# A change to a kernel

A Trainium2 kernel in raw Bass. Each change is traced through the code before it is run; then its result is given, and at the end why.

## The inputs

From the reference program:

~~~python
D_MODEL = 1024
BATCH = 1
SEQ = 128
DEPTH = 2
DEC_BATCH = 1
DEC_SEQ = 512
PAST_LEN = 128
GRID_W = 64
HEAD_DIM = 64
MLA_HEADS = 6
MLA_Q_LORA = 256
MLA_KV_LORA = 128
MLA_NOPE = 64
MLA_ROPE = 32
MLA_V = 64
NA_HEADS = 4
NA_WIN_ROWS = 8
NA_WIN_COLS = 16
GQA_HEADS = 6
GQA_KV_HEADS = 2
MIX_W = MLA_HEADS * MLA_V + NA_HEADS * HEAD_DIM + GQA_HEADS * HEAD_DIM
D_FF = -(-8 * D_MODEL // (3 * 256)) * 256
ROPE_THETA = 10000.0
Q_BLOCK = 128
EPS = 1e-6
NEG_INF = -1e30
OFF_CKV = MLA_Q_LORA
OFF_KROPE = OFF_CKV + MLA_KV_LORA
OFF_NA = OFF_KROPE + MLA_ROPE
OFF_GQA = OFF_NA + 3 * NA_HEADS * HEAD_DIM
OFF_GK = OFF_GQA + GQA_HEADS * HEAD_DIM
OFF_GV = OFF_GK + GQA_KV_HEADS * HEAD_DIM
IN_COLS = OFF_GV + GQA_KV_HEADS * HEAD_DIM
kernel_name = 'hybrid_mla_natten_gqa_diffusion_step'
~~~

The reference program's inputs, by name, type and shape:

~~~text
x_prompt: float32 [1, 128, 1024]
x_sample: float32 [1, 512, 1024]
cache_mla_ckv: float32 [1, 2, 128, 128]
cache_mla_krope: float32 [1, 2, 128, 32]
cache_na_k: float32 [1, 2, 128, 4, 64]
cache_na_v: float32 [1, 2, 128, 4, 64]
cache_gqa_k: float32 [1, 2, 128, 2, 64]
cache_gqa_v: float32 [1, 2, 128, 2, 64]
c: float32 [1, 1024]
c_ctx: float32 [1024]
w_ada: float32 [2, 1024, 6144]
b_ada: float32 [2, 6144]
norm_mix_g: float32 [2, 1024]
norm_ffn_g: float32 [2, 1024]
w_in: float32 [2, 1024, 1824]
mla_q_norm_g: float32 [2, 256]
mla_kv_norm_g: float32 [2, 128]
w_q_up: float32 [2, 256, 576]
w_kv_up: float32 [2, 128, 768]
na_rpb: float32 [2, 4, 15, 31]
gqa_q_norm_g: float32 [2, 64]
gqa_k_norm_g: float32 [2, 64]
w_out: float32 [2, 1024, 1024]
w_gate: float32 [2, 1024, 2816]
w_up: float32 [2, 1024, 2816]
w_down: float32 [2, 2816, 1024]
final_norm_g: float32 [1024]
~~~

## The kernel

This version passes the check below. Parts that the changes do not touch are left out, as marked.

~~~python
from contextlib import ExitStack
import concourse.bass as bass
from concourse import mybir
F32 = mybir.dt.float32
F32R = mybir.dt.float32r
ALU = mybir.AluOpType
ACT = mybir.ActivationFunctionType
AX = mybir.AxisListType
P = 128
DM = 1024
KD = DM // P
LAT, CTX, T = 512, 128, 640
HALF = T // 2
NT = T // P
DEPTH = 2
# ... lines 16 to 19 left out
G_V = OFF_G + 512
OFF_NA = G_V + 128
NA_Q, NA_K, NA_V = OFF_NA, OFF_NA + 256, OFF_NA + 512
# ... lines 23 to 27 left out
FB = 2816 // 256
# ... lines 29 to 33 left out
GATE = list(range(40, NADA))
REST = list(range(ADA1, GATE[0]))
# ... lines 36 to 41 stand in the diff
WIN = 713
MLA_SCALE = 96.0 ** -0.5
HD_SCALE = 0.125
HEADS = [("na", h) for h in range(4)] + [("mla", h) for h in range(6)] + [("gqa", h) for h in range(6)]
PAIR_TILE = [3, 4, 0, 1, 2, 5, 6, 7]
NH = len(HEADS)
NP = NH // 2
# ... lines 49 to 51 left out
NA_OFF = [0, 256, 640, 1024]
NA_COLS = 1280
BIAS_COLS = NA_COLS + 2 * P
BIAS_OFF = [0, 384, 768, 1280]
# ... lines 56 to 87 left out
        at = {3: [0, 2, 5, 7]}.get(g, [0, 6, 8, 9] if g >= 9 else [0, 5, 7, 8]) if g % 2 else [0, 2, 4, 6, 8, 9]
# ... lines 89 to 117 left out
    order = [("BM", 0)]
# ... lines 119 to 141 left out
MISC_AT = {s: n for n, s in enumerate(MISC)}
# ... lines 143 to 161 left out
def build(nc, a, out):
    ctx = ExitStack()
    with ctx:
        def sem(name):
            return ctx.enter_context(nc.semaphore(name))
        def sb(name, shape, dt=F32, scope=ctx):
            return scope.enter_context(nc.sbuf_tensor(name, shape, dt))
        x = sb("x", [P, KD, T])
        s0 = ExitStack()
# ... lines 171 to 176 stand in the diff
        rstd = sb("rstd", [P, T])
# ... lines 178 to 208 left out
        s1.close()
# ... lines 210 to 216 stand in the diff
        sq = sb("sq", [P, 2, T], F32, s2)
        ada_w1 = sb("ada_w1", [P, RING1 - RING2, DM], F32, s2)
# ... lines 219 to 230 left out
        wo = sb("wo", [P, 2, 2, KD, P], F32R, s3)
# ... lines 232 to 255 left out
        Q = sb("Q", [P, 2, 2, T], F32R)
# ... lines 257 to 259 left out
        V = sb("V", [P, 2, 2, 6, 192], F32R)
# ... lines 261 to 265 left out
        ps = ctx.enter_context(nc.psum_tensor("ps", [P, 8, 512], F32))
# ... lines 267 to 293 left out
        h_hi = sem("h_hi")
        h_ready = sem("h_ready")
# ... lines 296 to 347 left out
        y_ps = sem("y_ps")
        x_done = sem("x_done")
        gw_in = sem("gw_in")
        dw_in = sem("dw_in")
        gw_hi = sem("gw_hi")
        gate_ready = sem("gate_ready")
        up_ready = sem("up_ready")
        dw_hi = sem("dw_hi")
        dw_ready = sem("dw_ready")
        gu_ps = sem("gu_ps")
        sl_ready = sem("sl_ready")
# ... lines 359 to 364 stand in the diff
        act_own = sem("act_own")
# ... lines 366 to 370 left out
        XD = KD + FB * KD
# ... lines 372 to 425 left out
        def norm_unit(po, l, u):
# ... lines 427 to 432 left out
            else:
# ... lines 434 to 441 stand in the diff
                if before:
                    m, u = before[-1]
                    sp.wait_ge(dots, 2 * dot_at(m, u) + 2)
                sp.dma_start(dst, a["w_adaT"][l, t * P:(t + 1) * P, :]).then_inc(arrived, 16)
# ... lines 446 to 450 left out
            for l in range(DEPTH):
# ... lines 452 to 513 left out
                for o in range(KD):
# ... lines 515 to 518 left out
                    if o == 1:
                        sp.wait_ge(o_ready, l * 2 * NP + 2 * NP)
                        if l + 1 < DEPTH:
# ... lines 522 to 528 stand in the diff
                    if l == 0 and o >= 3:
                        for t in GATE[2:4] if o == 3 else GATE[o:o + 1]:
                            ada_load(l, t)
                if l + 1 < DEPTH:
# ... lines 533 to 539 stand in the diff
                    sp.dma_start(gw_raw[:, 1], a["w_up"][l, :, b * 256:(b + 1) * 256].rearrange("(k p) n -> p k n", p=P)).then_inc(gw_in, 16)
                    sp.wait_ge(dw_ready, l * FB + b)
                    sp.dma_start(dw_raw[:], a["w_down"][l, b * 256:(b + 1) * 256, :].rearrange("(j p) n -> p j n", p=P)).then_inc(dw_in, 16)
# ... lines 543 to 552 left out
        def _(pe):
            def split_mm(dst, lh, ll, rh, rl, start, stop):
                pe.matmul(dst, lh, rh, start=start, stop=False, skip_group_check=True)
                pe.matmul(dst, lh, rl, start=False, stop=False, skip_group_check=True)
                return pe.matmul(dst, ll, rh, start=False, stop=stop, skip_group_check=True)
# ... lines 558 to 569 left out
            def keep_warm(bank, tile, count):
                for _ in range(count):
                    pe.matmul(ps[:, bank, 0:tile.shape[-1]], tile[:, 0:P], tile, start=True, stop=True, skip_group_check=True)
            def end_norm(n):
                pe.wait_ge(acc_pool, n // 2 * (POOLED - 1))
                pe.wait_ge(x_done, n // 2 * XD - 2)
                token_sums(n, rstd, True, False)
                for k in range(POOLED, KD):
                    pe.wait_ge(sq_ready, n * KD + k + 1)
                    m = token_sums(n, sq4[:, k % 4], False, k == KD - 1)
                m.then_inc(ss_done, 1)
                keep_warm(0, act[:, 0, 0, 0:512], 4)
                spread_rstd(n)
                if n < 2 * DEPTH:
                    pe.wait_ge(wi_ready, n // 2 * IC + 1)
                    keep_warm(5, wi[:, 0, 0, 0, :], 18)
            def keep_busy(bank, count):
# ... lines 587 to 684 left out
            for l in range(DEPTH):
# ... lines 686 to 845 left out
                for o in range(KD):
# ... lines 847 to 857 left out
                    m.then_inc(y_ps, 1)
                n = 2 * l + 1
# ... lines 860 to 880 stand in the diff
                            for hf_ in range(2):
# ... lines 882 to 888 stand in the diff
                        m.then_inc(gu_ps, 1)
                def ffn_block(b, first):
# ... lines 891 to 901 left out
                    def down(o, j, hf_):
                        cols = slice(hf_ * HALF, (hf_ + 1) * HALF)
                        return split_mm(ps[:, 2 * (o % 4) + hf_, 0:HALF], dw[:, 0, j, o * P:(o + 1) * P],
                                        dw[:, 1, j, o * P:(o + 1) * P], act[:, j, 0, cols], act[:, j, 1, cols],
                                        j == 0, j == 1)
# ... lines 907 to 919 left out
                    for o in range(3, KD):
                        if o >= 4:
                            pe.wait_ge(x_done, l * XD + 1 + KD + b * KD + o - 3)
                        for hf_ in range(2):
# ... lines 924 to 932 stand in the diff
            def square(n, x_first, k):
                sc.wait_ge(x_done, x_first + k)
                if n % 2:
                    if k >= 2:
                        sc.wait_ge(acc_dve, n // 2 * (KD - 2) + max(1, k - 2))
                    dst = sq[:, k % 2]
# ... lines 939 to 948 left out
            def rms(n):
                sc.wait_ge(ss_done, n + 1)
                sums = ps[:, NORM_BANK[n], 0:2 * NT].rearrange("p (t a) -> p t a", a=2)[:, :, 0]
                sc.activation(rms5[:], sums, ACT.Sqrt, scale=1.0 / DM, bias=eps[:]).then_inc(rms_ready, 1)
            def modulated(l, nrm):
                base = l * 2 * KD + nrm * KD
                own = (2 * l + nrm) * (KD - len(HF_DVE))
                sc.wait_ge(coef_done, l * 2 + nrm + 1)
                for k in range(KD):
# ... lines 958 to 964 stand in the diff
                    if k in HF_DVE:
                        i.then_inc(h_hi, 1)
                    else:
# ... lines 968 to 974 stand in the diff
                if g >= 2:
                    sc.wait_ge(s_ready, l * UNITS + 5 * (g - 1))
                if kind == "na":
                    sc.activation(K[:, kb, 0, LAT:640], kc_na[:, h, :], ACT.Copy).then_inc(kc_hi, 1)
# ... lines 979 to 1049 left out
            for l in range(DEPTH):
# ... lines 1051 to 1176 left out
                for o in range(1, KD):
# ... lines 1178 to 1182 left out
                    if o == 1 and l + 1 < DEPTH:
                        sc.wait_ge(cond_in, 32)
                        sc.activation(silu_f[:], silu_f[:], ACT.Silu).then_inc(silu_done, 1)
                        sc.activation(warm[:, 1:2], eps[:], ACT.Sqrt)
                def gw_split(b, j):
# ... lines 1188 to 1196 stand in the diff
                modulated(l, 1)
                sc.activation(warm[:, 0:1], eps[:], ACT.Silu)
                def ffn_block(b, last):
                    base = (l * FB + b) * 4
                    for j in range(2):
                        for hf_ in range(2):
                            sc.wait_ge(gu_ps, base * 2 + 4 * j + hf_ + 1)
                            sc.activation(sl[:, hf_], ps[:, 4 * j + hf_, 0:HALF], ACT.Silu).then_inc(sl_ready, 1)
                        if j == 0:
                            sc.wait_ge(dw_in, 16 * (l * FB + b) + 16)
                            sc.wait_ge(y_ps, l * XD + KD + b * KD)
                            sc.activation(dw[:, 0], dw_raw[:], ACT.Copy).then_inc(dw_hi, 1)
                        for hf_ in range(2):
                            sc.wait_ge(mm_ready, base + 2 * j + hf_ + 1)
                            sc.activation(act[:, j, 0, hf_ * HALF:(hf_ + 1) * HALF], mm[:, hf_], ACT.Copy).then_inc(act_hi, 1)
                        if not last:
                            if j == 0:
# ... lines 1214 to 1227 stand in the diff
        @block.vector
        def _(ve):
            def f(t):
                return t.bitcast(F32)
            def lo(dst, src, hi):
                return ve.tensor_tensor(dst, src, f(hi), ALU.subtract)
# ... lines 1234 to 1273 left out
            def modulated(l, nrm):
# ... lines 1275 to 1278 left out
                for k in range(KD + 1):
                    if k < KD:
# ... lines 1281 to 1283 left out
                        if k in HF_DVE:
                            ve.wait_ge(tn_ready, base + k + 1)
                            if k >= 2:
# ... lines 1287 to 1300 stand in the diff
                    s0 = c0 - hf_ * HALF
                    i = ve.scalar_tensor_tensor(out=x[:, o, c0:c1], in0=ps[:, banks + hf_, s0:s0 + c1 - c0],
# ... lines 1303 to 1369 left out
            for l in range(DEPTH):
# ... lines 1371 to 1513 left out
                def gate_lo(b, j):
                    cols = slice(j * P, (j + 1) * P)
                    ve.wait_ge(gw_hi, 4 * (l * FB + b) + 2 * j + 1)
                    lo(gw[:, 0, 1, :, cols], gw_raw[:, 0, :, cols], gw[:, 0, 0, :, cols]).then_inc(gate_ready, 1)
                def up_lo(b, j):
                    cols = slice(j * P, (j + 1) * P)
                    ve.wait_ge(gw_hi, 4 * (l * FB + b) + 2 * j + 2)
                    lo(gw[:, 1, 1, :, cols], gw_raw[:, 1, :, cols], gw[:, 1, 0, :, cols]).then_inc(up_ready, 1)
# ... lines 1522 to 1529 stand in the diff
                                     b_ada[:, 0, GATE[0]:NADA].unsqueeze(2).broadcast_to([P, KD, 2]), ALU.add)
# ... lines 1531 to 1538 stand in the diff
                    base = (l * FB + b) * 4
                    def gated(j, hf_):
                        ve.wait_ge(sl_ready, base + 2 * j + hf_ + 1)
                        ve.wait_ge(gu_ps, base * 2 + 4 * j + 2 + hf_ + 1)
                        ve.wait_ge(act_ready, base + (hf_ + 1 if j else 0) + 1)
                        ve.tensor_tensor(mm[:, hf_], sl[:, hf_], ps[:, 4 * j + 2 + hf_, 0:HALF], ALU.mult).then_inc(mm_ready, 1)
                    def act_lo(j, hf_):
                        ve.wait_ge(act_hi, base + 2 * j + hf_ + 1)
                        cols = slice(hf_ * HALF, (hf_ + 1) * HALF)
                        lo(act[:, j, 1, cols], mm[:, hf_], act[:, j, 0, cols]).then_inc(act_ready, 1)
                    ahead = AHEAD[b] if l + 1 < DEPTH else []
                    for j in range(2):
                        for t in ahead[2 * j:2 * j + 2] if b else ():
                            ada(l + 1, t)
                        gated(j, 0)
                        gated(j, 1)
                        act_lo(j, 0)
                        act_lo(j, 1)
                        if j == 0:
                            down_lo(b)
                        if not last:
                            gate_lo(b + 1, j)
                            up_lo(b + 1, j)
                    for o in range(KD):
# ... lines 1563 to 1570 stand in the diff
                    ada_bias(l + 1, ADA1, NADA)
                    coefs(l + 1, 1)
# ... lines 1573 to 1579 left out
        def _(po):
# ... lines 1581 to 1609 left out
            for l in range(DEPTH):
# ... lines 1611 to 1643 left out
                for s in SCHED:
# ... lines 1645 to 1680 left out
                    elif s[0] == "GR" and s[1] >= (0 if l == 0 else LATE_G):
# ... lines 1682 to 1684 left out
                            if t:
                                po.wait_ge(g_roped, l * 4 + t)
# ... lines 1687 to 1692 stand in the diff
    t = np.arange(LAT)
    col, row = (t // ROWS).astype(np.float32), (t % ROWS).astype(np.float32)
# ... lines 1695 to 1712 left out
    return rope, mask, np.eye(P, dtype=np.float32)
def kernel(**inputs):
# ... lines 1715 to 1719 left out
    xs = g["x_sample"][0].reshape(ROWS, GRID_W, DM).transpose(1, 0, 2).reshape(LAT, DM)
    rpb = np.pad(g["na_rpb"].transpose(0, 1, 3, 2), ((0, 0), (0, 0), (16, 16), (0, 0)))
# ... lines 1722 to 1728 stand in the diff
        "w_ada_first": g["w_ada"][0, :, :BY_PE * P].reshape(KD, P, BY_PE // 2, 2 * P).transpose(2, 1, 0, 3),
# ... lines 1730 to 1760 left out
~~~

## The check

Each version is built for the chip and then run in the instruction-level simulator with its race detector on. The run must end, and the outputs must be finite and agree with the reference within bounds. A version can fail by a data race, a semaphore race, a deadlock, NaN or inf, wrong values, a read of memory that it has not written, or a refusal by the build. The simulator fills memory that was never written with NaN and refuses most reads of bytes that still belong to an earlier tile. The race detector takes semaphore waits and drains, with what follows from them, as order. Queue order serves between TensorE's matmuls and transposes, except in the row-tile case below; on another engine it does not order a compute instruction's write after an earlier compute instruction's read, whatever the distance. It also counts as data races, when nothing orders them, two engines on one PSUM bank and 32-partition quadrant, reads included; two matmuls from different row tiles of one tiling mode into one bank and quadrant; and two Pool instructions in which different Q7 cores both read or both write the same 16 partitions, the cores being counted from each operand's start partition. A wait on an engine's compute instruction covers its earlier compute instructions. Most reads of SBUF or PSUM bytes last written under another tensor's name are refused, padding included.

## Change 1, to the kernel above

~~~diff
--- before.py
+++ after.py
@@ -36,6 +36,14 @@
 REST_AT = [0, 0, 5, 10, 15, 20, 24]
 AHEAD = [list(range(NADA * b // (FB - 1), NADA * (b + 1) // (FB - 1))) for b in range(FB - 1)] + [[]]
 HF_DVE = (0, 4, 7)
+SEVEN = {1: 0}
+QB = FB - 1
+A11, S3, S2, S1, A22, A12, S4 = range(7)
+PRODUCTS = [(0, A11, "B11", True), (1, S2, "t2", True), (2, S3, "T3", True), (3, S1, "t1", True),
+            (0, A12, "B21", False), (2, A22, "T4", False), (3, S4, "B22", False)]
+SPLITS = [slice(A11, A22 + 1, 4), slice(S3, S1 + 1, 2), slice(S2, S2 + 1), slice(A12, S4 + 1)]
+PIECES = [(1, 1), (0, 0), (1, 0), (0, 1)]
+DOWN_BANK = [4, 6, 0, 2]
 NORM_BANK = [5, 3, 1, 3, 1]
 POOLED = 5
 KEYS = 768
@@ -171,6 +179,14 @@
         pT3 = sb("pT3", [P, 2, 512], F32R, s0)
         still = sb("still", [P, 512], F32R, s0)
         s0.close()
+        s10 = ExitStack()
+        xlo = sb("xlo", [P, 512], F32R, s10)
+        xhi = sb("xhi", [P, 512], F32R, s10)
+        first_m = sb("first_m", [P, 3, HALF], F32, s10)
+        s10.close()
+        s11 = ExitStack()
+        xraw = sb("xraw", [P, 512], F32, s11)
+        s11.close()
         ada_w = sb("ada_w", [P, 2, DM])
         mod = sb("mod", [P, DEPTH, NADA, 2])
         coef = sb("coef", [P, 2, KD, 2])
@@ -210,7 +226,27 @@
         s7 = ExitStack()
         ada_n = sb("ada_n", [P, BY_PE // 2, KD, 2 * P], F32, s7)
         s7.close()
+        s12 = ExitStack()
+        hT_f = sb("hT_f", [P, KD, 2, T], F32, s12)
+        s12.close()
         hT = sb("hT", [P, KD, 2, T], F32R)
+        s13 = ExitStack()
+        hS1 = sb("hS1", [P, 4, 4, HALF], F32R, s13)
+        hS2 = sb("hS2", [P, 4, 4, HALF], F32R, s13)
+        act2 = sb("act2", [P, 2, 2, T], F32R, s13)
+        wlo = sb("wlo", [P, 14, 512], F32R, s13)
+        whi = sb("whi", [P, 14, 512], F32R, s13)
+        dlo = sb("dlo", [P, 2, DM], F32R, s13)
+        dhi = sb("dhi", [P, 2, DM], F32R, s13)
+        s13.close()
+        s14 = ExitStack()
+        hS1_f = sb("hS1_f", [P, 4, 4, HALF], F32, s14)
+        h_all = sb("h_all", [P, 4, 4, HALF], F32, s14)
+        sb("pad_act2", [P, 2, 2, T], F32, s14)
+        wraw = sb("wraw", [P, 14, 512], F32, s14)
+        sb("pad_whi", [P, 14, 512], F32, s14)
+        draw = sb("draw", [P, 2, DM], F32, s14)
+        s14.close()
         s2 = ExitStack()
         tn = sb("tn", [P, 2, T], F32, s2)
         hf = sb("hf", [P, 2, T], F32, s2)
@@ -359,6 +395,27 @@
         mm_ready = sem("mm_ready")
         act_hi = sem("act_hi")
         act_ready = sem("act_ready")
+        first_in = [sem(f"first_in{i}") for i in range(3)]
+        first_hi = sem("first_hi")
+        first_ready = sem("first_ready")
+        quarter_in = [sem(f"quarter_in{i}") for i in range(2)]
+        sum_in = [sem(f"sum_in{i}") for i in range(2)]
+        s4_done = [sem(f"s4_done{i}") for i in range(2)]
+        quarter_hi = [sem(f"quarter_hi{i}") for i in range(2)]
+        quarter_ready = [sem(f"quarter_ready{i}") for i in range(2)]
+        product_ps = [sem(f"product_ps{i}") for i in range(2)]
+        p1_out = [sem(f"p1_out{i}") for i in range(2)]
+        joined = [sem(f"joined{i}") for i in range(2)]
+        hs_raw = sem("hs_raw")
+        hs_hi = sem("hs_hi")
+        hs_ready = sem("hs_ready")
+        silu_ready = sem("silu_ready")
+        m_ready = sem("m_ready")
+        piece_hi = sem("piece_hi")
+        piece_ready = sem("piece_ready")
+        down_in = sem("down_in")
+        down_hi = sem("down_hi")
+        down_ready = sem("down_ready")
         dve_own = sem("dve_own")
         dots = sem("dots")
         pool_own = sem("pool_own")
@@ -434,8 +491,35 @@
                 t = probs[:, g % 2, i, :]
             po.wait_ge(rinv_ready, l * UNITS + u + 1)
             po.tensor_scalar(t, t, rinv[:, u:u + 1], 1.0, ALU.mult, ALU.mult).then_inc(p_ready, 1)
+        def flat(bank):
+            return ps[:, bank:bank + 2, :].rearrange("p a b -> p (a b)")
+        def h_of(l, nrm, k):
+            if nrm and l in SEVEN:
+                return h_all[:, k % 4, 2 * (k // 4):2 * (k // 4) + 2, :].rearrange("p a b -> p (a b)")
+            return hf[:, k % 2]
+        def first_slot(w, j, kh):
+            n = 4 * w + 2 * j + kh
+            return (xlo[:], xhi[:]) if n == 7 else (wlo[:, 7 + n], whi[:, 7 + n])
+        def first_piece(j, hf_):
+            n = 2 * j + hf_
+            return rstd[:, HALF:T] if n == 3 else first_m[:, n]
+        def temp(n):
+            return rstd[:, 0:HALF] if n == 8 else hT_f[:, n // 2, n % 2, HALF:T]
+        GATE_T, UP_T = {(0, 1): 0, (1, 1): 1, (1, 0): 2, (0, 0): 3, "U2": 8}, {(0, 1): 4, (1, 1): 5, (1, 0): 6, (0, 0): 7, "U2": 4}
         @block.sync
         def _(sp):
+            def quarters(l, m, b, after):
+                src = a["gate_q" if m == 0 else "up_q"][SEVEN[l], b]
+                s = 7 * m
+                if after:
+                    sp.wait_ge(product_ps[m], after + 3)
+                sp.dma_start(wraw[:, s + A11:s + S2 + 1], src[0].unsqueeze(1).broadcast_to([P, 3, 512])).then_inc(quarter_in[m], 16)
+                if after:
+                    sp.wait_ge(product_ps[m], after + 6)
+                sp.dma_start(wraw[:, s + S1:s + A22 + 1], src[3].unsqueeze(1).broadcast_to([P, 2, 512])).then_inc(quarter_in[m], 16)
+                sp.dma_start(wraw[:, s + A12], src[1]).then_inc(quarter_in[m], 16)
+            def down_load(l, b):
+                sp.dma_start(draw[:], a["w_down"][l, b * 256:(b + 1) * 256, :].rearrange("(j p) n -> p j n", p=P)).then_inc(down_in, 16)
             def ada_load(l, t):
                 dst, arrived, _, _ = ada_slot(l, t)
                 before = slot_users(l, t)
@@ -522,7 +606,14 @@
                             sp.dma_start(silu_f[:], a["cond"].unsqueeze(0).broadcast_to([P, 2, DM])).then_inc(cond_in, 16)
                             for t in GATE[:2]:
                                 ada_load(l, t)
-                    if o == 3:
+                    if o == 3 and l in SEVEN:
+                        gate, up = a["gate_q"][SEVEN[l], 0], a["up_q"][SEVEN[l], 0]
+                        sp.dma_start(wraw[:, 7:11], gate.rearrange("q p n -> p q n")).then_inc(first_in[0], 16)
+                        sp.dma_start(wraw[:, 11:14], up[0:3].rearrange("q p n -> p q n")).then_inc(first_in[1], 16)
+                        sp.dma_start(xraw[:], up[3]).then_inc(first_in[2], 16)
+                        quarters(l, 0, 1, 0)
+                        down_load(l, 0)
+                    elif o == 3:
                         sp.dma_start(gw_raw[:, 0], a["w_gate"][l, :, 0:256].rearrange("(k p) n -> p k n", p=P)).then_inc(gw_in, 16)
                         sp.dma_start(gw_raw[:, 1], a["w_up"][l, :, 0:256].rearrange("(k p) n -> p k n", p=P)).then_inc(gw_in, 16)
                         sp.dma_start(dw_raw[:], a["w_down"][l, 0:256, :].rearrange("(j p) n -> p j n", p=P)).then_inc(dw_in, 16)
@@ -533,7 +624,16 @@
                     sp.wait_ge(y_ps, l * XD + KD)
                     for t in AHEAD[0]:
                         ada_load(l + 1, t)
-                for b in range(1, FB):
+                for b in range(1, FB) if l in SEVEN else ():
+                    n = SEVEN[l] * QB + b - 1
+                    if b == 1:
+                        sp.wait_ge(gu_ps, l * FB * 8 + 8)
+                    quarters(l, 1, b, 7 * (n - 1) if b > 1 else 0)
+                    if b + 1 < FB:
+                        quarters(l, 0, b + 1, 7 * n)
+                    sp.wait_ge(y_ps, l * XD + KD + KD * b)
+                    down_load(l, b)
+                for b in () if l in SEVEN else range(1, FB):
                     sp.wait_ge(gate_ready, 2 * (l * FB + b))
                     sp.wait_ge(up_ready, 2 * (l * FB + b))
                     sp.dma_start(gw_raw[:, 0], a["w_gate"][l, :, b * 256:(b + 1) * 256].rearrange("(k p) n -> p k n", p=P)).then_inc(gw_in, 16)
@@ -860,21 +960,31 @@
                 pe.wait_ge(acc_dve, (l + 1) * (KD - 2))
                 pe.wait_ge(x_done, l * XD + KD)
                 token_sums(n, rstd, True, False)
-                keep_warm(2, wo[:, 1, 0, 0:4, :].rearrange("p a b -> p (a b)"), 4)
+                if l in SEVEN:
+                    pe.wait_ge(first_hi, 3 * SEVEN[l] + 1)
+                old = whi[:, 7] if l in SEVEN else wo[:, 1, 0, 0:4, :].rearrange("p a b -> p (a b)")
+                keep_warm(2, old, 4)
                 pe.wait_ge(sq_ready, n * KD + KD)
                 token_sums(n, sq[:, (KD - 1) % 2], False, True).then_inc(ss_done, 1)
-                keep_warm(2, wo[:, 1, 0, 0:4, :].rearrange("p a b -> p (a b)"), 4)
+                keep_warm(2, old, 4)
                 spread_rstd(n)
-                keep_warm(2, wo[:, 1, 0, 0:4, :].rearrange("p a b -> p (a b)"), 10)
+                keep_warm(2, old, 10)
                 def gate_up(j, w, hf_, k):
                     cols = slice(hf_ * HALF, (hf_ + 1) * HALF)
+                    if l in SEVEN:
+                        ll, lh = (v[:, k % 4 * P:(k % 4 + 1) * P] for v in first_slot(w, j, k // 4))
+                        return split_mm(ps[:, 4 * j + 2 * w + hf_, 0:HALF], lh, ll, hT[:, k, 0, cols], hT[:, k, 1, cols],
+                                        k == 0, k == KD - 1)
                     return split_mm(ps[:, 4 * j + 2 * w + hf_, 0:HALF], gw[:, w, 0, k, j * P:(j + 1) * P],
                                     gw[:, w, 1, k, j * P:(j + 1) * P], hT[:, k, 0, cols], hT[:, k, 1, cols],
                                     k == 0, k == KD - 1)
                 def first_gate_up():
                     pe.wait_ge(x_done, l * XD + 1 + KD)
-                    pe.wait_ge(gate_ready, 2 * l * FB + 2)
-                    pe.wait_ge(up_ready, 2 * l * FB + 1)
+                    if l in SEVEN:
+                        pe.wait_ge(first_ready, 3 * SEVEN[l] + 2)
+                    else:
+                        pe.wait_ge(gate_ready, 2 * l * FB + 2)
+                        pe.wait_ge(up_ready, 2 * l * FB + 1)
                     for k in range(KD):
                         pe.wait_ge(h_ready, l * 2 * KD + KD + k + 1)
                         for j, w in ((0, 0), (0, 1), (1, 0)):
@@ -882,7 +992,10 @@
                                 m = gate_up(j, w, hf_, k)
                                 if k == KD - 1:
                                     m.then_inc(gu_ps, 1)
-                    pe.wait_ge(up_ready, 2 * l * FB + 2)
+                    if l in SEVEN:
+                        pe.wait_ge(first_ready, 3 * SEVEN[l] + 3)
+                    else:
+                        pe.wait_ge(up_ready, 2 * l * FB + 2)
                     for hf_ in range(2):
                         for k in range(KD):
                             m = gate_up(1, 1, hf_, k)
@@ -924,9 +1037,81 @@
                             for j in range(2):
                                 m = down(o, j, hf_)
                         m.then_inc(y_ps, 1)
-                ffn_block(0, True)
-                with pe.Fori(1, FB) as b:
-                    ffn_block(b, False)
+                def moving(name, q, k):
+                    if name in ("B11", "B21", "B22"):
+                        c0 = HALF if name[2] == "2" else 0
+                        return hT[:, k + (4 if name[1] == "2" else 0), q, c0:c0 + HALF]
+                    if name in ("t1", "T3"):
+                        return hS1[:, k, (2 if name == "T3" else 0) + q]
+                    return hS2[:, k, q if name == "t2" else 3 - q]
+                def products(m, n):
+                    for i, (bank, slot, name, start) in enumerate(PRODUCTS):
+                        if i == 0:
+                            pe.wait_ge(quarter_ready[m], 4 * n + 1)
+                        elif i == 1:
+                            pe.wait_ge(quarter_ready[m], 4 * n + 3)
+                        elif i == 4:
+                            pe.wait_ge(quarter_ready[m], 4 * n + 4)
+                            pe.wait_ge(p1_out[m], n + 1)
+                        elif i == 5:
+                            pe.wait_ge(joined[m], 5 * n + 2)
+                        elif i == 6:
+                            pe.wait_ge(joined[m], 5 * n + 3)
+                        for k in range(4):
+                            cols = slice(k * P, (k + 1) * P)
+                            i_ = split_mm(ps[:, 4 * m + bank, 0:HALF], whi[:, 7 * m + slot, cols], wlo[:, 7 * m + slot, cols],
+                                          moving(name, 0, k), moving(name, 1, k), start and k == 0, k == 3)
+                        i_.then_inc(product_ps[m], 1)
+                def seven_down(b, last):
+                    n = SEVEN[l] * QB + b - 1
+                    def down(o, j, hf_):
+                        cols = slice(hf_ * HALF, (hf_ + 1) * HALF)
+                        c0 = 0 if hf_ else 512 - HALF
+                        return split_mm(ps[:, DOWN_BANK[o % 4] + hf_, c0:c0 + HALF], dhi[:, j, o * P:(o + 1) * P],
+                                        dlo[:, j, o * P:(o + 1) * P], act2[:, j, 0, cols], act2[:, j, 1, cols], j == 0, j == 1)
+                    pe.wait_ge(down_ready, SEVEN[l] * FB + b + 1)
+                    early = 0
+                    if last:
+                        pe.wait_ge(piece_ready, 4 * n + 3)
+                        early = 1
+                        for j in range(2):
+                            down(0, j, 0)
+                        pe.wait_ge(x_done, l * XD + 1 + KD + b * KD)
+                        pe.wait_ge(piece_ready, 4 * n + 4)
+                    elif isinstance(b, int) and b == 0:
+                        pe.wait_ge(act_ready, l * FB * 4 + 5)
+                    else:
+                        pe.wait_ge(piece_ready, 4 * n + 4)
+                    for o in range(KD):
+                        if o == 2 and not last:
+                            pe.wait_ge(silu_ready, 4 * n + 6)
+                        if o == 3 and not last:
+                            pe.wait_ge(joined[0], 5 * n + 10)
+                        if o >= 4:
+                            pe.wait_ge(x_done, l * XD + 1 + KD + b * KD + o - 3)
+                        for hf_ in range(early if o == 0 else 0, 2):
+                            for j in range(2):
+                                m = down(o, j, hf_)
+                        m.then_inc(y_ps, 1)
+                def seven_block(b, n, first):
+                    if not first:
+                        pe.wait_ge(x_done, l * XD + 1 + KD + (b - 1) * KD)
+                    products(0, n)
+                    seven_down(b - 1, False)
+                    pe.wait_ge(x_done, l * XD + 1 + KD + (b - 1) * KD + 6)
+                    products(1, n)
+                if l in SEVEN:
+                    first_gate_up()
+                    pe.wait_ge(mm_ready, l * FB * 4 + 2)
+                    pe.wait_ge(hs_ready, 2 * SEVEN[l] + 2)
+                    seven_block(1, SEVEN[l] * QB, True)
+                    with pe.Fori(2, FB) as b:
+                        seven_block(b, b + (SEVEN[l] * QB - 1), False)
+                    seven_down(FB - 1, True)
+                else:
+                    ffn_block(0, True)
+                    with pe.Fori(1, FB) as b:
+                        ffn_block(b, False)
                 end_norm(2 * l + 2)
         @block.scalar
         def _(sc):
@@ -958,7 +1143,8 @@
                     sc.wait_ge(tn_ready, base + k + 1)
                     if k not in HF_DVE and k >= 2:
                         sc.wait_ge(h_ready, base + k - 1)
-                    out = hT[:, k, 0] if k in HF_DVE else hf[:, k % 2]
+                    own_hf = h_of(l, nrm, k)
+                    out = hT[:, k, 0] if k in HF_DVE else own_hf
                     for q, (c0, c1) in enumerate(((0, LAT), (LAT, T))):
                         i = sc.activation(out[:, c0:c1], tn[:, k % 2, c0:c1], ACT.Identity,
                                           bias=mod[:, l, 24 * nrm + k, q:q + 1], scale=coef[:, nrm, k, q:q + 1])
@@ -968,7 +1154,7 @@
                         own += 1
                         i.then_inc(hf_act, 1)
                         sc.wait_ge(hf_act, own)
-                        sc.activation(hT[:, k, 0], hf[:, k % 2], ACT.Copy).then_inc(h_hi, 1)
+                        sc.activation(hT[:, k, 0], own_hf, ACT.Copy).then_inc(h_hi, 1)
             def cached_keys(l, g):
                 kind, h = HEADS[g]
                 gb, (kb, new_keys) = g % 2, key_slot(g)
@@ -1188,9 +1374,17 @@
                     cols = slice(j * P, (j + 1) * P)
                     for w in range(2):
                         sc.activation(gw[:, w, 0, :, cols], gw_raw[:, w, :, cols], ACT.Copy).then_inc(gw_hi, 1)
-                sc.wait_ge(gw_in, 32 * l * FB + 32)
-                gw_split(0, 0)
-                gw_split(0, 1)
+                if l in SEVEN:
+                    sc.wait_ge(first_in[0], 16 * SEVEN[l] + 16)
+                    sc.activation(whi[:, 7:11], wraw[:, 7:11], ACT.Copy).then_inc(first_hi, 1)
+                    sc.wait_ge(first_in[1], 16 * SEVEN[l] + 16)
+                    sc.activation(whi[:, 11:14], wraw[:, 11:14], ACT.Copy).then_inc(first_hi, 1)
+                    sc.wait_ge(first_in[2], 16 * SEVEN[l] + 16)
+                    sc.activation(xhi[:], xraw[:], ACT.Copy).then_inc(first_hi, 1)
+                else:
+                    sc.wait_ge(gw_in, 32 * l * FB + 32)
+                    gw_split(0, 0)
+                    gw_split(0, 1)
                 for k in range(5, KD):
                     square(2 * l + 1, l * XD + 2, k)
                 rms(2 * l + 1)
@@ -1214,14 +1408,97 @@
                                 sc.wait_ge(gw_in, 32 * (l * FB + b) + 64)
                             sc.wait_ge(gu_ps, base * 2 + 4 * j + 4)
                             gw_split(b + 1, j)
-                with sc.Fori(0, FB - 1) as b:
-                    ffn_block(b, False)
-                ffn_block(FB - 1, True)
+                def quarter_split(m, n, e):
+                    if e == 0:
+                        sc.wait_ge(quarter_in[m], 48 * n + 48)
+                    elif e < 3:
+                        sc.wait_ge(sum_in[m], 32 * n + 16 * e)
+                    else:
+                        sc.wait_ge(s4_done[m], n + 1)
+                    g = slice(SPLITS[e].start + 7 * m, SPLITS[e].stop + 7 * m, SPLITS[e].step)
+                    sc.activation(whi[:, g], wraw[:, g], ACT.Copy).then_inc(quarter_hi[m], 1)
+                def p1_copy(m, n):
+                    sc.wait_ge(product_ps[m], 7 * n + 1)
+                    sc.activation(temp((UP_T if m else GATE_T)["U2"]), ps[:, 4 * m, 0:HALF], ACT.Copy).then_inc(p1_out[m], 1)
+                def silu_of(n, e):
+                    dst = temp(GATE_T[PIECES[e]])
+                    if e == 1:
+                        sc.wait_ge(product_ps[0], 7 * n + 5)
+                        i = sc.activation(dst, ps[:, 0, 0:HALF], ACT.Silu)
+                    else:
+                        sc.wait_ge(joined[0], 5 * n + (3 if e == 0 else e + 2))
+                        i = sc.activation(dst, dst, ACT.Silu, scale=1.0 if e == 3 else -1.0)
+                    i.then_inc(silu_ready, 1)
+                def piece(n, e):
+                    j, hf_ = PIECES[e]
+                    sc.wait_ge(m_ready, 4 * n + e + 1)
+                    sc.activation(act2[:, j, 0, hf_ * HALF:(hf_ + 1) * HALF], temp(UP_T[j, hf_]), ACT.Copy).then_inc(piece_hi, 1)
+                def down_split(b):
+                    sc.wait_ge(down_in, 16 * (SEVEN[l] * FB + b) + 16)
+                    sc.activation(dhi[:], draw[:], ACT.Copy).then_inc(down_hi, 1)
+                def seven_block(b, n, first, last):
+                    if not first:
+                        sc.wait_ge(joined[0], 5 * n)
+                        sc.wait_ge(m_ready, 4 * n)
+                    p1_copy(0, n)
+                    quarter_split(1, n, 0)
+                    silu_of(n, 0)
+                    silu_of(n, 1)
+                    silu_of(n, 2)
+                    silu_of(n, 3)
+                    for e in range(1, 4):
+                        quarter_split(1, n, e)
+                    if not last:
+                        quarter_split(0, n + 1, 0)
+                    if not first:
+                        sc.wait_ge(piece_ready, 4 * n)
+                    p1_copy(1, n)
+                    if not last:
+                        quarter_split(0, n + 1, 1)
+                    piece(n, 0)
+                    piece(n, 1)
+                    if not last:
+                        quarter_split(0, n + 1, 2)
+                    piece(n, 2)
+                    piece(n, 3)
+                    if not last:
+                        quarter_split(0, n + 1, 3)
+                    down_split(b)
+                if l in SEVEN:
+                    n0, base = SEVEN[l] * QB, l * FB * 4
+                    down_split(0)
+                    quarter_split(0, n0, 0)
+                    sc.wait_ge(hs_raw, 2 * SEVEN[l] + 1)
+                    for c in (0, 2):
+                        i = sc.activation(hS1[:, :, c], hS1_f[:, :, c + 1], ACT.Copy)
+                    i.then_inc(hs_hi, 1)
+                    sc.wait_ge(hs_raw, 2 * SEVEN[l] + 2)
+                    for c in (0, 3):
+                        i = sc.activation(hS2[:, :, c], h_all[:, :, 1 if c == 0 else 2], ACT.Copy)
+                    i.then_inc(hs_hi, 1)
+                    for e in range(1, 4):
+                        quarter_split(0, n0, e)
+                    for j in range(2):
+                        for hf_ in range(2):
+                            sc.wait_ge(gu_ps, base * 2 + 4 * j + hf_ + 1)
+                            sc.activation(first_piece(j, hf_), ps[:, 4 * j + hf_, 0:HALF], ACT.Silu).then_inc(sl_ready, 1)
+                        for hf_ in range(2):
+                            sc.wait_ge(mm_ready, base + 2 * j + hf_ + 1)
+                            sc.activation(act2[:, j, 0, hf_ * HALF:(hf_ + 1) * HALF], first_piece(j, hf_), ACT.Copy).then_inc(act_hi, 1)
+                    seven_block(1, n0, True, False)
+                    with sc.Fori(2, FB - 1) as b:
+                        seven_block(b, b + (n0 - 1), False, False)
+                    seven_block(FB - 1, n0 + QB - 1, False, True)
+                else:
+                    with sc.Fori(0, FB - 1) as b:
+                        ffn_block(b, False)
+                    ffn_block(FB - 1, True)
                 sc.activation(warm[:, 0:1], eps[:], ACT.Sqrt)
                 if l + 1 < DEPTH:
                     sc.wait_ge(gu_ps, (l + 1) * FB * 8)
                     wi_split(l + 1, 0)
-                sc.wait_ge(act_ready, (l + 1) * FB * 4 + 1)
+                if l not in SEVEN:
+                    sc.wait_ge(act_ready, (l + 1) * FB * 4 + 1)
                 for k in range(KD):
                     square(2 * l + 2, (l + 1) * XD + 1 - KD + 1, k)
                 rms(2 * l + 2)
@@ -1287,14 +1564,14 @@
                                 ve.wait_ge(h_ready, base + k - 1)
                             own += 1
                             for q, (c0, c1) in enumerate(((0, LAT), (LAT, T))):
-                                i = ve.tensor_scalar(hf[:, k % 2, c0:c1], tn[:, k % 2, c0:c1], coef[:, nrm, k, q:q + 1],
+                                i = ve.tensor_scalar(h_of(l, nrm, k)[:, c0:c1], tn[:, k % 2, c0:c1], coef[:, nrm, k, q:q + 1],
                                                      mod[:, l, 24 * nrm + k, q:q + 1], ALU.mult, ALU.add)
                             i.then_inc(hf_dve, 1)
                     if k >= 1:
                         if k - 1 in HF_DVE:
                             ve.wait_ge(hf_dve, own - (1 if k in HF_DVE else 0))
                         ve.wait_ge(h_hi, base + k)
-                        lo(hT[:, k - 1, 1], hf[:, (k - 1) % 2], hT[:, k - 1, 0]).then_inc(h_ready, 1)
+                        lo(hT[:, k - 1, 1], h_of(l, nrm, k - 1), hT[:, k - 1, 0]).then_inc(h_ready, 1)
             def residual(l, y, o, banks, part):
                 ve.wait_ge(y_ps, y)
                 for hf_, c0, c1, q in ((0, 0, HALF, 0), (1, HALF, LAT, 0), (1, LAT, T, 1)):
@@ -1522,8 +1799,16 @@
                 def down_lo(b):
                     ve.wait_ge(dw_hi, l * FB + b + 1)
                     lo(dw[:, 1], dw_raw[:], dw[:, 0]).then_inc(dw_ready, 1)
-                gate_lo(0, 0)
-                gate_lo(0, 1)
+                def first_lo(e):
+                    ve.wait_ge(first_hi, 3 * SEVEN[l] + e + 1)
+                    g = (slice(7, 11), slice(11, 14))[e] if e < 2 else None
+                    dst, src, hi = (wlo[:, g], wraw[:, g], whi[:, g]) if e < 2 else (xlo[:], xraw[:], xhi[:])
+                    lo(dst, src, hi).then_inc(first_ready, 1)
+                if l in SEVEN:
+                    first_lo(0)
+                else:
+                    gate_lo(0, 0)
+                    gate_lo(0, 1)
                 if l == 0:
                     ve.wait_ge(dots, 2 * dot_at(0, NADA - 1) + 2)
                     ve.tensor_tensor(mod[:, 0, GATE[0]:NADA, :], mod[:, 0, GATE[0]:NADA, :],
@@ -1531,8 +1816,12 @@
                 add_square(l, 5)
                 add_square(l, 6)
                 residual(l, l * XD + KD, KD - 1, 2 + 2 * ((KD - 1) % 3), 2)
-                up_lo(0, 0)
-                up_lo(0, 1)
+                if l in SEVEN:
+                    first_lo(1)
+                    first_lo(2)
+                else:
+                    up_lo(0, 0)
+                    up_lo(0, 1)
                 inverse(2 * l + 1)
                 modulated(l, 1)
                 def ffn_block(b, last):
@@ -1563,8 +1852,152 @@
                         residual(l, l * XD + KD + b * KD + o + 1, o, 2 * (o % 4), 5)
                     for t in ahead[4:] if b else ahead:
                         ada(l + 1, t)
-                for b in range(FB):
-                    ffn_block(b, b == FB - 1)
+                def quarter_lo(m, n, e):
+                    ve.wait_ge(quarter_hi[m], 4 * n + e + 1)
+                    g = slice(SPLITS[e].start + 7 * m, SPLITS[e].stop + 7 * m, SPLITS[e].step)
+                    lo(wlo[:, g], wraw[:, g], whi[:, g]).then_inc(quarter_ready[m], 1)
+                def fourth_sum(m, n):
+                    ve.wait_ge(sum_in[m], 32 * n + 32)
+                    if n > SEVEN[l] * QB:
+                        ve.wait_ge(product_ps[m], 7 * n)
+                    elif m:
+                        ve.wait_ge(gu_ps, l * FB * 8 + 8)
+                    ve.tensor_tensor(wraw[:, 7 * m + S4], wraw[:, 7 * m + S2], wraw[:, 7 * m + A12], ALU.add).then_inc(s4_done[m], 1)
+                def join(m, n, e):
+                    at = UP_T if m else GATE_T
+                    u2 = temp(at["U2"])
+                    if e == 0:
+                        ve.wait_ge(p1_out[m], n + 1)
+                    ve.wait_ge(product_ps[m], 7 * n + (2, 3, 4, 6, 7)[e])
+                    if e in (1, 2):
+                        ve.wait_ge(joined[m], 5 * n + e)
+                    if e == 0:
+                        i = ve.tensor_tensor(u2, ps[:, 4 * m + 1, 0:HALF], u2, ALU.add)
+                    elif e == 1:
+                        i = ve.tensor_tensor(temp(at[1, 1]), ps[:, 4 * m + 2, 0:HALF], u2, ALU.add)
+                    elif e == 2:
+                        i = ve.tensor_tensor(temp(at[1, 1]), ps[:, 4 * m + 3, 0:HALF], temp(at[1, 1]), ALU.add)
+                    else:
+                        i = ve.tensor_tensor(temp(at[1, 0] if e == 3 else at[0, 1]), ps[:, 4 * m + (2 if e == 3 else 3), 0:HALF], u2, ALU.add)
+                    i.then_inc(joined[m], 1)
+                def gated_piece(n, e):
+                    t, u = temp(GATE_T[PIECES[e]]), temp(UP_T[PIECES[e]])
+                    ve.wait_ge(silu_ready, 4 * n + e + 1)
+                    if e == 1:
+                        ve.wait_ge(product_ps[1], 7 * n + 5)
+                        i = ve.tensor_tensor(u, t, ps[:, 4, 0:HALF], ALU.mult)
+                    else:
+                        ve.wait_ge(joined[1], 5 * n + (3 if e == 0 else e + 2))
+                        if e == 3:
+                            i = ve.tensor_tensor(u, t, u, ALU.mult)
+                        else:
+                            i = ve.scalar_tensor_tensor(out=u, in0=t, scalar=-1.0, in1=u, op0=ALU.mult, op1=ALU.mult)
+                    i.then_inc(m_ready, 1)
+                def piece_lo(n, e):
+                    j, hf_ = PIECES[e]
+                    cols = slice(hf_ * HALF, (hf_ + 1) * HALF)
+                    ve.wait_ge(piece_hi, 4 * n + e + 1)
+                    lo(act2[:, j, 1, cols], temp(UP_T[j, hf_]), act2[:, j, 0, cols]).then_inc(piece_ready, 1)
+                def seven_residual(b, o):
+                    ve.wait_ge(y_ps, l * XD + KD + b * KD + o + 1)
+                    y = flat(DOWN_BANK[o % 4])
+                    for c0, c1, q in ((0, LAT, 0), (LAT, T, 1)):
+                        i = ve.scalar_tensor_tensor(out=x[:, o, c0:c1], in0=y[:, 512 - HALF + c0:512 - HALF + c1],
+                                                    scalar=mod[:, l, 5 * KD + o, q:q + 1], in1=x[:, o, c0:c1],
+                                                    op0=ALU.mult, op1=ALU.add)
+                    i.then_inc(x_done, 1)
+                def down_part(b):
+                    ve.wait_ge(down_hi, SEVEN[l] * FB + b + 1)
+                    lo(dlo[:], draw[:], dhi[:]).then_inc(down_ready, 1)
+                def other_operands():
+                    B11, B12, B21, B22 = (h_all[:, :, c] for c in range(4))
+                    ve.wait_ge(h_ready, l * 2 * KD + 2 * KD)
+                    ve.tensor_tensor(hS1_f[:, :, 1], B11, B12, ALU.subtract).then_inc(dve_own, 1)
+                    ve.tensor_tensor(hS1_f[:, :, 3], B22, B12, ALU.subtract).then_inc(hs_raw, 1)
+                    ve.wait_ge(dve_own, DEPTH * NT + 2 * SEVEN[l] + 1)
+                    ve.wait_ge(hs_raw, 2 * SEVEN[l] + 1)
+                    ve.scalar_tensor_tensor(out=B12, in0=hS1_f[:, :, 1], scalar=-1.0, in1=B22, op0=ALU.mult,
+                                            op1=ALU.subtract).then_inc(dve_own, 1)
+                    ve.wait_ge(dve_own, DEPTH * NT + 2 * SEVEN[l] + 2)
+                    ve.scalar_tensor_tensor(out=B21, in0=B12, scalar=-1.0, in1=B21, op0=ALU.mult,
+                                            op1=ALU.subtract).then_inc(hs_raw, 1)
+                    ve.wait_ge(hs_hi, 2 * SEVEN[l] + 1)
+                    lo(hS1[:, :, 1::2], hS1_f[:, :, 1::2], hS1[:, :, 0::2]).then_inc(hs_ready, 1)
+                    ve.wait_ge(hs_hi, 2 * SEVEN[l] + 2)
+                    lo(hS2[:, :, 1:3], h_all[:, :, 1:3], hS2[:, :, 0::3]).then_inc(hs_ready, 1)
+                def seven_first():
+                    base, n0 = l * FB * 4, SEVEN[l] * QB
+                    other_operands()
+                    down_part(0)
+                    quarter_lo(0, n0, 0)
+                    quarter_lo(0, n0, 1)
+                    fourth_sum(0, n0)
+                    quarter_lo(0, n0, 2)
+                    quarter_lo(0, n0, 3)
+                    for j in range(2):
+                        for hf_ in range(2):
+                            ve.wait_ge(sl_ready, base + 2 * j + hf_ + 1)
+                            ve.wait_ge(gu_ps, base * 2 + 4 * j + 2 + hf_ + 1)
+                            ve.tensor_tensor(first_piece(j, hf_), first_piece(j, hf_), ps[:, 4 * j + 2 + hf_, 0:HALF],
+                                             ALU.mult).then_inc(mm_ready, 1)
+                        for hf_ in range(2):
+                            cols = slice(hf_ * HALF, (hf_ + 1) * HALF)
+                            ve.wait_ge(act_hi, base + 2 * j + hf_ + 1)
+                            lo(act2[:, j, 1, cols], first_piece(j, hf_), act2[:, j, 0, cols]).then_inc(act_ready, 1)
+                def seven_block(b, last):
+                    n = SEVEN[l] * QB + b - 1
+                    join(0, n, 0)
+                    quarter_lo(1, n, 0)
+                    join(0, n, 1)
+                    join(0, n, 2)
+                    if b > 1:
+                        down_part(b - 1)
+                    join(0, n, 3)
+                    join(0, n, 4)
+                    seven_residual(b - 1, 0)
+                    quarter_lo(1, n, 1)
+                    seven_residual(b - 1, 1)
+                    fourth_sum(1, n)
+                    seven_residual(b - 1, 2)
+                    quarter_lo(1, n, 2)
+                    seven_residual(b - 1, 3)
+                    quarter_lo(1, n, 3)
+                    seven_residual(b - 1, 4)
+                    if not last:
+                        quarter_lo(0, n + 1, 0)
+                    for o in range(5, KD):
+                        seven_residual(b - 1, o)
+                    join(1, n, 0)
+                    if not last:
+                        quarter_lo(0, n + 1, 1)
+                    join(1, n, 1)
+                    join(1, n, 2)
+                    gated_piece(n, 0)
+                    if not last:
+                        fourth_sum(0, n + 1)
+                    gated_piece(n, 1)
+                    piece_lo(n, 0)
+                    join(1, n, 3)
+                    gated_piece(n, 2)
+                    piece_lo(n, 1)
+                    if not last:
+                        quarter_lo(0, n + 1, 2)
+                    join(1, n, 4)
+                    gated_piece(n, 3)
+                    piece_lo(n, 2)
+                    piece_lo(n, 3)
+                    if not last:
+                        quarter_lo(0, n + 1, 3)
+                if l in SEVEN:
+                    seven_first()
+                    for b in range(1, FB):
+                        seven_block(b, b == FB - 1)
+                    down_part(FB - 1)
+                    for o in range(KD):
+                        seven_residual(FB - 1, o)
+                else:
+                    for b in range(FB):
+                        ffn_block(b, b == FB - 1)
                 if l + 1 < DEPTH:
                     ada_bias(l + 1, 0, ADA1)
                     coefs(l + 1, 0)
@@ -1687,6 +2120,17 @@
                         i = rotate_step(j, *g_turn(t, ztmp[:]))
                         if j == 3:
                             i.then_inc(g_roped, 1)
+                def sums(m, b):
+                    n = SEVEN[l] * QB + b - 1
+                    src = a["gate_q" if m == 0 else "up_q"][SEVEN[l], b]
+                    po.wait_ge(quarter_in[m], 48 * n + 48)
+                    po.dma_start(wraw[:, 7 * m + S3:7 * m + S1 + 1], src[2].unsqueeze(1).broadcast_to([P, 3, 512]),
+                                 accum_op=ALU.add).then_inc(sum_in[m], 16)
+                    po.wait_ge(sum_in[m], 32 * n + 16)
+                    po.dma_start(wraw[:, 7 * m + S2], src[3], accum_op=ALU.add).then_inc(sum_in[m], 16)
+                for b in range(1, FB) if l in SEVEN else ():
+                    sums(0, b)
+                    sums(1, b)
                 add_squares(l)
 def constants():
     import numpy as np
@@ -1722,7 +2166,12 @@
     rpb = rpb.reshape(DEPTH, 4, 63 * 15)[:, :, ::-1]
     w_in = np.concatenate([g["w_in"][:, :, :416], g["w_in"][:, :, 1184:], g["w_in"][:, :, 416:1184]], 2)
     feat = lambda v: v.reshape(*v.shape[:-1], -1, P)
+    seven = sorted(SEVEN)
+    def quarters(w):
+        w = w[seven].reshape(len(seven), 2, 4, P, FB, 2, P).transpose(0, 4, 5, 1, 3, 2, 6)
+        return w.reshape(len(seven), FB, 4, P, 4 * P)
     arrays = {
+        "gate_q": quarters(g["w_gate"]), "up_q": quarters(g["w_up"]),
         "x": np.concatenate([xs, g["x_prompt"][0]], 0).T,
         "cond": np.stack([g["c"][0], g["c_ctx"]]),
         "condT": feat(np.stack([g["c"][0], g["c_ctx"]])).transpose(2, 1, 0),
~~~

### Trace

1. Hunks in order.
- Constants: `SEVEN = {1: 0}`, slot numbers, the `PRODUCTS` order, `SPLITS`, `PIECES`, `DOWN_BANK`.
- Allocations: aliases `xlo`/`xhi`/`first_m`, `xraw`, `hT_f` over `hT`; an s13 group (`hS1`, `hS2`, `act2`, `wlo`, `whi`, `dlo`, `dhi`) and its F32 twin s14, both starting where `s2` starts.
- 21 new semaphore names, some in pairs.
- Helpers `flat`, `h_of`, `first_slot`, `first_piece`, `temp`.
- SP: quarter loads and down loads for layer 1.
- PE: first block from new slots, seven products in banks 0-7, new down products.
- ScalarE and VectorE: splits, joins, pieces, residuals for layer 1; the final `act_ready` wait is skipped.
- Pool: accumulating DMAs into `wraw`.
- Host: `gate_q`, `up_q`.

2. Are the weight quarters right? The host transposes to (layer, b, j, kh, p, k, n), so q = 2j + kh: src[0..3] = A11, A12, A21, A22. SP fills slots 0-2 with A11, 3-4 with A22, 5 with A12. Pool adds A21 to slots 1-3, then A22 to slot 2. Results: S3 = A11+A21, S1 = A21+A22, S2 = A11+A21+A22. `fourth_sum` gives S4 = S2+A12. Between the two accumulations stands `po.wait_ge(sum_in[m], 32 * n + 16)`, which the Trainium skill requires for accumulates over the same bytes. Pool is also the right issuer for an accumulating DMA.

3. Are the moving operands right? `h_of` puts k and the halves into `h_all[..., c]` with c = 0..3 for B11, B12, B21, B22. `other_operands` forms t1 = B11-B12, T3 = B22-B12, t2 = -t1-B22, T4 = -t2-B21. High parts go to `hS1` 0 and 2 and `hS2` 0 and 3; low parts to 1, 3 and 1, 2. `moving` picks `3 - q` for T4, so high is 3 and low is 2. Consistent.
Algebra: bank 0 holds P1, then C11 = A11B11+A12B21. U2 = P1+S2t2; adding S3T3 and S1t1 gives -C22. For example, the A11B11 terms are 1-1 = 0, the A21B12 terms are S2t2: +1, S3T3: -1, S1t1: -1, total -1. So C22 is negated, and ScalarE uses scale -1.0 for piece 0. For C12 (e = 3), U2+S1t1+S4B22 has A11B12: +1 and A12B22: +1, positive, which matches `1.0 if e == 3`. VectorE multiplies the negated up pieces by -1.0 too.

4. In-place aliases: does any low split destroy a later source? `quarter_lo` order is e0 (slots 0, 4), e1 (1, 3), `fourth_sum` (reads 2, 5), e2 (2), e3 (5, 6). The S2 and A12 raw bytes are still `wraw` when summed. `hS2` slots 0 and 3 overwrite B11 and B22 only after `hs_raw` 2, when both are dead. Closed by that order.

5. Temporaries: `temp(0..7)` are columns 320:640 of `hT` for k = 0..3. `moving` reads B11 at 0:320, B21 and B22 at k = 4..7; the B12 area is no longer read after `first_gate_up`. Does a join write before that? It needs `product_ps`, which PE raises after `first_gate_up` in its own order. Closed.

6. PSUM handoffs, first trip b = 1, n = 0. `products(0, 0)` starts after `mm_ready` 44+2 = 46, when banks 0-3 have been read. Product 4 accumulates into bank 0 after `p1_out[0]` >= 1; product 5 into bank 2 after `joined[0]` >= 2; product 6 into bank 3 after `joined[0]` >= 3. `seven_down(0)` uses banks 4-7 after `act_ready` 49, the passing base plus 4 pieces with its offset of one. At o = 2 it waits `silu_ready` >= 2 for banks 0 and 1, at o = 3 `joined[0]` >= 5 for banks 2 and 3. `products(1, 0)` waits for residual 5, which frees banks 4-7.
Middle trip b = 5, n = 4: `products(0, 4)` waits for all residuals of block 3; `seven_down(4)` has n = 3 and waits `piece_ready` 16, `silu_ready` 18 and `joined[0]` 25, the same events one block later.
Last: `seven_down(10)`, n = 9: `piece_ready` 39, then 40, which four pieces a block for ten blocks supply. o = 0, half 0 writes bank 4 columns 192:512 while pieces 3's readers use SBUF (`temp`) after `joined[1]`; piece 2 in `piece_ready` 39 follows all joins in VectorE's order. No conflict found.

7. Load reuse: `quarters(l, 1, b)` for b = 2 has after = 0, since 7 * (n - 1) = 0 with n = 1. Does it then load `wraw` 7-12 while `products(1, 0)` still reads `wlo`?
Correction: at b = 2, n = 0*10 + 1 = 1, so `after` would be 0 and no wait is issued on `product_ps[1]` by the `if after` test if the argument were a bare previous total. 8. Step 7 followed through. `quarters` guards both waits with `if after:`, and `after` is a product count. The loop passes `7 * n` for m = 0 with n = b - 1 (as `SEVEN[1] * QB` is 0).
- b = 1: `quarters(l, 0, 2, 0)`. Zero is false, so `product_ps[0]` >= 3 and >= 6 are not waited for.
- b = 2: `quarters(l, 1, 2, 7 * (1 - 1))` = 0, so `product_ps[1]` is not waited for either.
- b = 3: after = 7, and the waits 10 and 13 appear. Middle and last trips are guarded.

9. Does another SP wait cover the gap at b = 1? SP waits only `sp.wait_ge(gu_ps, l * FB * 8 + 8)`, which `first_gate_up` completes, then issues the block-1 up load and at once the block-2 gate load. PE runs `products(0, 0)` after `first_gate_up`, so the wait does not cover it. The load writes `wraw` slots 0-5, the bytes that `wlo` slots 0-5 occupy. PE reads `wlo[:, 0]` in product 0, `wlo[:, 2]` in product 1 and so on, all after `gu_ps` 96. Nothing orders them with the DMA. The load also overwrites the low parts with raw values before use.
For b = 2, m = 1, the preceding wait is `y_ps` >= XD + 2 * KD, which follows `seven_down(0)`; `products(1, 0)` comes after that, so slots 7-12 are unguarded too.

10. Remaining places. `end_norm(4)` still has `keep_warm(0, act[:, 0, 0, 0:512], 4)`, and layer 1 now writes `act2`, never `act`. The declaration of `act` is left out, so whether its bytes were overwritten is not shown. That read comes after all blocks anyway. Pool's `sums(0, 2)` adds onto the early load, behind `quarter_in[0]` 96, and so shares the same disorder.

11. Weighing: the arithmetic, bank handoffs and aliases close. The zero-valued `after` leaves the block-2 gate load unordered against PE's reads of block 1 on every schedule, and the same for the up load. The `act` read is later and undecided. A name-mismatch refusal on `wlo` could surface instead of the race report, but the unordered access is the primary fault. The forecast is a data race on the `wraw`/`wlo` slots.

Verdict before the run: it fails with a data race (chance of passing: 5 in 100).

### Result

The version failed with a data race.

~~~text
RaceCondition: Single-core race (core 0)
WRITE(wraw) without proper synchronization with prior op WRITE(wraw) that updates sum_in0 to 16, but this WRITE only waited on sum_in0 >= 0. Both are SDMA packets (numbered per (queue, engine) ring, over the whole run, in the order their producers registered them): prior is packets on SWDGE queue 0 (qPoolDynamic) engines 0,1,2,3,4,5,6,7,8,9,10,11,12,13,14,15 (#6 on engine 0); current is packets on HWDGE queue of SP (qSPDynamicHW) engines 0,1,2,3,4,5,6,7,8,9,10,11,12,13,14,15 (#205 on engine 0): different DMA queues, and nothing but a waited semaphore orders packets across queues. Remedy: wait  [cut]
Prior Instruction I-15083 :  PL DMACopy wait:S[quarter_in0]>=48 out=[dt.float32@wraw_set+512:[[7168, 128], [512, 3], [1, 512]]] in=[dt.float32@in_gate_q_set+393216:[[512, 128], [0, 3], [1, 512]]] queue=qPoolDynamic mode=Copy oob_is_err=True cce_op=AluOpType.add single_packet=False ant_dge_precooked=False  update:S[sum_in0]+=16
Current Instruction I-409 :  SP DMACopy out=[dt.float32@wraw_set:[[7168, 128], [512, 3], [1, 512]]] in=[dt.float32@in_gate_q_set+524288:[[512, 128], [0, 3], [1, 512]]] queue=qSPDynamicHW mode=Copy oob_is_err=True cce_op=AluOpType.bypass single_packet=False ant_dge_precooked=True  update:S[quarter_in0]+=16
~~~

## Trying a fix

Steps 8 and 9 hold: a truthiness test drops the first reuse waits. I-409 is the block-2 gate load, at 2 * 262144 = 524288; prior I-15083 is Pool's first block-1 sum, at 393216, raising sum_in0 to 16. The remedy is cut. None must mean no earlier user, while 0 still waits. The new end also needs mending: `DOWN_BANK` puts o = 6 in banks 0 and 1, used early by `end_norm(4)`, and `act` is stale.

~~~diff
--- before.py
+++ after.py
@@ -512,8 +512,8 @@
                 src = a["gate_q" if m == 0 else "up_q"][SEVEN[l], b]
                 s = 7 * m
-                if after:
+                if after is not None:
                     sp.wait_ge(product_ps[m], after + 3)
                 sp.dma_start(wraw[:, s + A11:s + S2 + 1], src[0].unsqueeze(1).broadcast_to([P, 3, 512])).then_inc(quarter_in[m], 16)
-                if after:
+                if after is not None:
                     sp.wait_ge(product_ps[m], after + 6)
                 sp.dma_start(wraw[:, s + S1:s + A22 + 1], src[3].unsqueeze(1).broadcast_to([P, 2, 512])).then_inc(quarter_in[m], 16)
@@ -612,5 +612,5 @@
                         sp.dma_start(wraw[:, 11:14], up[0:3].rearrange("q p n -> p q n")).then_inc(first_in[1], 16)
                         sp.dma_start(xraw[:], up[3]).then_inc(first_in[2], 16)
-                        quarters(l, 0, 1, 0)
+                        quarters(l, 0, 1, None)
                         down_load(l, 0)
                     elif o == 3:
@@ -629,5 +629,5 @@
                     if b == 1:
                         sp.wait_ge(gu_ps, l * FB * 8 + 8)
-                    quarters(l, 1, b, 7 * (n - 1) if b > 1 else 0)
+                    quarters(l, 1, b, 7 * (n - 1) if b > 1 else None)
                     if b + 1 < FB:
                         quarters(l, 0, b + 1, 7 * n)
@@ -673,5 +673,6 @@
             def end_norm(n):
                 pe.wait_ge(acc_pool, n // 2 * (POOLED - 1))
-                pe.wait_ge(x_done, n // 2 * XD - 2)
+                seven = n // 2 - 1 in SEVEN
+                pe.wait_ge(x_done, n // 2 * XD + (1 if seven else -2))
                 token_sums(n, rstd, True, False)
                 for k in range(POOLED, KD):
@@ -679,5 +680,5 @@
                     m = token_sums(n, sq4[:, k % 4], False, k == KD - 1)
                 m.then_inc(ss_done, 1)
-                keep_warm(0, act[:, 0, 0, 0:512], 4)
+                keep_warm(0, hT[:, KD - 1, 0, 0:512] if seven else act[:, 0, 0, 0:512], 4)
                 spread_rstd(n)
                 if n < 2 * DEPTH:
~~~

Block-2 loads now wait for product counts 3 and 6, which PE reaches from data already loaded, so no cycle arises. Products follow the splits and sums, so Pool's writes are ordered too. `end_norm(4)` waits for 2 * XD + 1, the count that the last `square` already needs, and reads a live `hT` slice that no temporary covers. The risk left is a hidden overlap of `sq4` or another left-out tensor with the new group. Chance of passing: 66 in 100.

The patched version passed the check.

The pass bears out that the waits for the zero counts cure the reported fault; the patched version was not run on a chip. The `end_norm` hunks were not tested alone and rest on left-out lines: where `token_sums` writes, and what lies over `act`. "banks 0 and 1, used early" is false for bank 0: its `keep_warm` follows the last `sq_ready`. The wait for `2 * XD + 1` gives up the overlap of the pooled sum with the last three residuals.

## Why change 1 failed

The deciding rule, in the message, is that only a waited semaphore orders packets of different DMA queues; the Trainium skill's DMA page agrees, and says that a plain write landing inside an accumulate is lost. Before the change, every reload of `gw_raw` waited for `gate_ready` and `up_ready` without a condition. A chip could be harmed too: the early load can replace low parts that `products(0, 0)` has yet to read (not run).

The trace in hindsight. The forecast was right. Step 8 decided it: zero `after` skips both waits. Step 9 named PE's reads as the victims; the reported partner is Pool's block-1 accumulate, which step 10 places only in `sums(0, 2)`, but the cause is the same.

Step 6's "No conflict found" is likely false, as is step 11's "bank handoffs and aliases close". `end_norm(4)` waits for `x_done` 2·XD-2 of a final 2·XD+1, so residuals 5, 6 and 7 may be pending. Output 6 uses `DOWN_BANK[2]`, banks 0 and 1, while `NORM_BANK[4]` is 1. `token_sums` is left out, so that collision is likely, not run; the patched version waits for the full count instead.

Step 10's doubt about `act` stays unsettled by the run; the patched version reads `hT` there for layer 1.

To carry over. When a count doubles as a "no wait" flag, evaluate it on the first trip, where a legitimate count may be zero. When output banks are permuted, recheck which bank the following norm writes while the last residuals are pending.
